# A change to a kernel

A Trainium2 kernel in raw Bass. Each change is traced through the code before it is run; then its result is given, and at the end why.

## The inputs

From the reference program:

~~~python
D_MODEL = 1024
BATCH = 1
SEQ = 1024
DEPTH = 1
DEC_BATCH = 8
DEC_SEQ = 8
PAST_LEN = 8192
PAGE_SIZE = 128
H_A = 4
DK_A = 128
DV_A = 128
CONV_A = 4
CHUNK_A = 64
H_B = 4
DH_B = 128
H_IDX = 8
D_IDX = 64
TOPK_MAX = 256
Q_BLOCK = 128
N_BUCKETS = 32
MAX_DIST = 2048
D_FF = 2816
CONV_F = 3
EPS = 1e-6
QKV_A = H_A * (2 * DK_A + DV_A)
IN_SIZES = (QKV_A, H_A, H_A, H_A * DV_A, 3 * H_B * DH_B, H_IDX * D_IDX, D_IDX, H_IDX, D_MODEL, D_MODEL)
IN_TOTAL = sum(IN_SIZES)
kernel_name = 'hybrid_deltanet_dsa_convffn_step'
_drawn_inputs = setup_inputs
def setup_inputs(seed: int = 0) -> dict:
    key = jax.random.key(seed)
    ks = jax.random.split(key, 32)
    f32 = jnp.float32
    n_pages = PAST_LEN // PAGE_SIZE
    n_used = DEC_BATCH * n_pages
    n_pool = n_used + n_used // 4
    def nrm(k, shape, scale):
        return jax.random.normal(k, shape, f32) * scale
    page_table = jax.random.permutation(ks[0], n_pool)[:n_used].reshape(DEC_BATCH, n_pages).astype(jnp.int32)
    dt = jnp.exp(jax.random.uniform(ks[13], (DEPTH, H_A), f32, math.log(1e-3), math.log(1e-1)))
    return {
        'x_prompt': nrm(ks[1], (BATCH, SEQ, D_MODEL), 1.0),
        'x_sample': nrm(ks[2], (DEC_BATCH, DEC_SEQ, D_MODEL), 1.0),
        'cache_k': nrm(ks[3], (DEPTH, n_pool, PAGE_SIZE, H_B, DH_B), 1.0),
        'cache_v': nrm(ks[4], (DEPTH, n_pool, PAGE_SIZE, H_B, DH_B), 1.0),
        'cache_idx_k': nrm(ks[5], (DEPTH, n_pool, PAGE_SIZE, D_IDX), 1.0),
        'state_a_conv': nrm(ks[6], (DEPTH, DEC_BATCH, CONV_A - 1, QKV_A), 1.0),
        'state_a_rec': nrm(ks[7], (DEPTH, DEC_BATCH, H_A, DK_A, DV_A), 0.1),
        'state_ffn_conv': nrm(ks[8], (DEPTH, DEC_BATCH, CONV_F - 1, 2 * D_FF), 1.0),
        'page_table': page_table,
        'w_in': nrm(ks[9], (DEPTH, D_MODEL, IN_TOTAL), D_MODEL ** -0.5),
        'conv_a_w': nrm(ks[10], (DEPTH, CONV_A, QKV_A), CONV_A ** -0.5),
        'a_log': jnp.log(jax.random.uniform(ks[11], (DEPTH, H_A), f32, 1.0, 16.0)),
        'dt_bias': dt + jnp.log(-jnp.expm1(-dt)),
        'norm_a_g': 1.0 + nrm(ks[12], (DEPTH, DV_A), 0.02),
        'w_proj_a': nrm(ks[14], (DEPTH, H_A * DV_A, D_MODEL), (H_A * DV_A) ** -0.5),
        'w_proj_b': nrm(ks[15], (DEPTH, H_B * DH_B, D_MODEL), (H_B * DH_B) ** -0.5),
        'w_out': nrm(ks[16], (DEPTH, D_MODEL, D_MODEL), D_MODEL ** -0.5),
        'rel_bias': nrm(ks[17], (N_BUCKETS, H_B), 0.5),
        'norm1_g': 1.0 + nrm(ks[18], (DEPTH, D_MODEL), 0.02),
        'norm2_g': 1.0 + nrm(ks[19], (DEPTH, D_MODEL), 0.02),
        'w_up': nrm(ks[20], (DEPTH, D_MODEL, 2 * D_FF), D_MODEL ** -0.5),
        'conv_f_w': nrm(ks[21], (DEPTH, CONV_F, 2 * D_FF), CONV_F ** -0.5),
        'conv_f_b': nrm(ks[22], (DEPTH, 2 * D_FF), 0.02),
        'w_down': nrm(ks[23], (DEPTH, D_FF, D_MODEL), D_FF ** -0.5),
        'final_g': 1.0 + nrm(ks[24], (D_MODEL,), 0.02),
    }
def setup_inputs(seed=0):
    import zlib
    import numpy as np
    out = dict(_drawn_inputs(seed))
    spreads = {}
    factors = {'norm_a_g': 8.0, 'norm2_g': 2.807, 'conv_f_b': 4.082, 'final_g': 8.119, 'rel_bias': 3.41}
    for name, (base, spread) in spreads.items():
        noise = np.random.default_rng([zlib.crc32(name.encode()), seed]).standard_normal(out[name].shape)
        drawn = base * np.exp(spread * noise) if base else spread * noise
        out[name] = __import__('jax').numpy.asarray(drawn.astype(out[name].dtype))
    for name, factor in factors.items():
        out[name] = (out[name] * factor).astype(out[name].dtype)
    return out
~~~

## The kernel

This version passes the check below. Parts that the changes do not touch are left out, as marked.

~~~python
from contextlib import ExitStack
import numpy as np
import concourse.bass as bass
from concourse import mybir
F32 = mybir.dt.float32
F32R = mybir.dt.float32r
BF16 = mybir.dt.bfloat16
I32 = mybir.dt.int32
U32 = mybir.dt.uint32
ALU = mybir.AluOpType
ACT = mybir.ActivationFunctionType
AX = mybir.AxisListType
# ... lines 13 to 39 left out
PR_Z, PR_Q, PR_K, PR_GA, PR_GB, PR_N = 12, 16, 20, 24, 32, 40
# ... lines 41 to 103 left out
def program(nc, a, o, s):
    with ExitStack() as ctx:
# ... lines 106 to 110 left out
        def sem(name):
            phase.append(nc.alloc_semaphore(name))
            return phase[-1]
# ... lines 114 to 118 left out
        def sems(name, n):
            return [sem(f"{name}{k}") for k in range(n)]
        base = sb("base", BASE)
# ... lines 122 to 170 left out
        STG = [at(stg + b * T, T) for b in range(4)]
# ... lines 172 to 224 left out
        SUMSQ, RN1, PARTS = STG[2], STG[3], STG[1]
        assert top[0] <= ARENA, top[0]
        own_a, own_v, own_g, s_const = lasting("own_act"), lasting("own_dve"), lasting("own_pool"), lasting("consts_in")
        s_wix, s_x, s_wsm, s_wixg = sems("idx_weights_in", 4), sems("x_in", 4), sem("small_weights_in"), sem("idx_weights_scaled")
        s_sq, s_sqa1, s_sqmm, s_ln1 = sem("squares"), sem("squares_added"), sem("squares_summed"), sem("squares_log")
        s_std, s_xn, s_sel = sem("deviation"), sem("normed"), sem("selector")
        s_full, s_free = sems("pp_full", 2), sems("pp_free", 2)
# ... lines 232 to 234 left out
        s_pt, s_pix, s_pg = sem("page_table_in"), sem("page_rows"), sems("pages_in", 4)
        s_ktp, s_kte, s_dot, s_dotp = sem("kt_psum"), sems("kt_out", 2), sems("dots_done", 2), sems("dots_psum", 2)
        s_rle, s_cmb, s_sce = sems("relu_out", 2), sems("combined", 2), sem("scores_out")
        s_nk, s_nke = sem("new_scores_psum"), sem("new_scores_out")
        s_load, _, s_sto = sems("weights_in", 2), None, sems("stored", 4)
        s_vps, s_vst, s_vo = sem("v_psum"), sems("v_staged", 2), sems("v_stored", 2)
        s_qks, s_qkp, s_qke, s_qso = sem("qk_sample_in"), sem("qk_sample_psum"), sem("qk_sample_out"), sem("qk_sample_stored")
        s_ptr, s_lists, s_ltp, s_idx = sem("page_rows_in"), sem("lists"), sem("lists_psum"), sem("indices")
        s_lg, s_rpe, s_rpu = sem("prompt_dots"), sems("prompt_relu", 2), sems("prompt_relu_used", 2)
        s_seek, s_cnt, s_low, s_flip = sem("candidates"), sem("candidates_counted"), sem("candidate_too_high"), sem("bits_to_flip")
        s_thr, s_side = sem("thresholds"), sem("sides")
        s_kgi, s_kgm, s_kgu = sems("keys_in", 2), sems("keys_times_queries", 2), sems("keys_summed", 2)
        N_SEEK = BITS + 1
        s_qbc = sems("queries_in", 2)
        s_ci, s_cv, s_cva, s_cvo = sems("conv_in", 3), sem("conv_done"), sem("conv_silu"), sems("conv_stored", 4)
# ... lines 250 to 294 left out
        def thirds_out(act, out, b, func):
            act.activation(out[:, 0:2 * THIRD].rearrange("p (g n) -> p g n", n=THIRD),
                           PP[b][:, 0:1024].rearrange("p (g n) -> p g n", n=512)[:, :, 0:THIRD], func)
            return act.activation(out[:, 2 * THIRD:T], PP[b][:, 1024:1024 + T - 2 * THIRD], func)
# ... lines 299 to 301 left out
        with nc.Block() as block:
            @block.sync
            def _(sp):
# ... lines 305 to 313 left out
                sp.wait_ge(s_free[1], 3)
# ... lines 315 to 317 left out
                with sp.Fori(0, N_A // 2) as i:
                    for b in range(2):
                        for c in range(4):
                            sp.wait_ge(s_free[c % 2], i * 4 + (U0[c % 2] + 2 * b + c // 2 + 1))
                            sp.dma_start(s["PR"][bass.ds(i * 8 + (4 * b + c), 1), :, :].rearrange("o p n -> p (o n)"),
                                         STG[c]).then_inc(s_sto[c], 16)
# ... lines 324 to 328 left out
                sp.dma_start(QKS, s["PR"][PR_Q:PR_Q + 8, :, SEQ:T].rearrange("c p t -> p c t")).then_inc(s_qks, 16)
# ... lines 330 to 341 left out
                for g in range(16):
                    c = g % 4
                    sp.wait_ge(s_gat, g + 1)
                    sp.dma_start(s["PR"][PR_GA + g], STG[c]).then_inc(s_sto[c], 16)
# ... lines 346 to 390 left out
            def _(pe):
                pe.wait_ge(s_const, 32)
                uses = [0, 0]
                def project(b, K, weights, rhs, used=None):
                    n = uses[b] if used is None else used
                    if used is not None or n:
                        pe.wait_ge(s_free[b], n)
# ... lines 398 to 426 left out
                pe.wait_ge(s_free[0], uses[0])
# ... lines 428 to 433 left out
                pe.wait_ge(s_free[0], uses[0])
# ... lines 435 to 467 left out
                pe.wait_ge(s_free[1], uses[1])
# ... lines 469 to 535 left out
                for b in range(2):
                    pe.wait_ge(s_free[b], uses[b])
# ... lines 538 to 541 left out
                    for hh in range(2):
                        last = pe.transpose(BK[7][:, (2 * n + hh) * NS:(2 * n + hh + 1) * NS],
                                            LST[name][0:NS, hh * P:(hh + 1) * P], ident[0:NS, 0:NS])
                last.then_inc(s_ltp, 1)
                def norm_sums(n):
                    pe.wait_ge(s_sqa, n + 1)
                    if n:
                        pe.wait_ge(s_nrt, n)
                    for half in range(2):
                        last = pe.matmul(BK[6 + half], C("ONES"), SQ[n % 4][:, half * 512:(half + 1) * 512], start=True, stop=True)
                    last.then_inc(s_nmp, 1)
                pe.wait_ge(s_idx, 1)
                for g in range(GATES_FIRST, 16):
                    gate_chunk(g)
                    if 0 <= g - ROOT_AFTER < NORMED:
                        norm_sums(g - ROOT_AFTER)
            @block.scalar
            def _(act):
                own = Own(act, own_a)
                act.dma_start(const, a["CONST"]).then_inc(s_const, 16)
                act.dma_start(vec, a["VEC"]).then_inc(s_const, 16)
                for k in range(KD):
                    act.wait_ge(s_x[k // 2], 16)
                    if k >= 2:
                        act.wait_ge(s_sqa1, max(1, k - 2))
                    act.activation(STG[k % 2], X[:, k, :], ACT.Square).then_inc(s_sq, 1)
                act.wait_ge(s_sqmm, 1)
                act.wait_ge(s_const, 32)
                act.activation(STG[0][:, 0:SEQ], psum[:, 3072:4096], ACT.Ln, scale=1.0 / DM, bias=eps).then_inc(s_ln1, 1)
                act.wait_ge(s_sqmm, 2)
                act.activation(STG[0][:, SEQ:T], BK[6][:, 0:NS], ACT.Ln, scale=1.0 / DM, bias=eps).then_inc(s_ln1, 1)
                act.wait_ge(s_ln1, 2)
                act.activation(RN1, STG[0], ACT.Exp, scale=-0.5).then_inc(s_std, 1)
                act.wait_ge(s_full[0], 3)
                thirds_out(act, PARTS, 0, ACT.Copy).then_inc(s_free[0], 1)
                act.wait_ge(s_sm, 1)
                act.activation(smw[:, 0:NT, :], BK[6][:, 0:NT * 16].rearrange("p (t c) -> p t c", c=16), ACT.Copy)
                act.activation(smw[0:NS, NT, :], BK[6][0:NS, NT * 16:(NT + 1) * 16], ACT.Copy)
                act.activation(smw[:, NT + 1, :], BK[6][:, (NT + 1) * 16:(NT + 2) * 16], ACT.Copy).then_inc(s_smc, 1)
                with act.Fori(0, 8) as j:
                    for g in range(4):
                        for bb in range(2):
                            act.wait_ge(s_cmb[bb], j * 4 + g)
                            act.wait_ge(s_dotp[bb], j * 4 + (g + 1))
                            act.activation(RL[bb], BK[2 + bb], ACT.Relu).then_inc(s_rle[bb], 1)
                u = 0
                for i in TILES:
                    L = P * (i + 1)
                    for h in range(HI):
                        if u >= 2:
                            act.wait_ge(s_rpu[u % 2], u // 2)
                        act.wait_ge(s_lg, u + 1)
                        act.activation(RP[u % 2][:, 0:L], psum[:, 1024 * (u % 4):1024 * (u % 4) + L], ACT.Relu,
                                       scale=wabs[:, i, h:h + 1]).then_inc(s_rpe[u % 2], 1)
                        u += 1
                def chunk_out(n):
                    b = n % 2
# ... lines 599 to 605 stand in the diff
                        act.wait_ge(s_vo[t % 2], 16 * (t // 2))
                    act.wait_ge(s_vps, t + 1)
                    act.activation(VST[t % 2][0:n, :], BK[6 + t % 2][0:n, :], ACT.Copy).then_inc(s_vst[t % 2], 1)
                def sample_qk_out(b):
                    act.wait_ge(s_vo[b], 16 * (5 - b))
                    act.wait_ge(s_qkp, b + 1)
                    act.activation(VST[b][0:NS, :], BK[6 + b][0:NS, :], ACT.Copy).then_inc(s_qke, 1)
                def projection_out(n):
                    if n < 4 * N_A:
                        chunk_out(n)
                    elif n < 4 * N_A + NT + 1:
                        values_out(n - 4 * N_A)
                    else:
                        sample_qk_out(n - 4 * N_A - NT - 1)
                def gate_out(g):
                    act.wait_ge(s_sto[g % 4], 16 * (N_A + g // 4))
                    act.wait_ge(s_gp, g + 1)
                    thirds_out(act, STG[g % 4], g % 2, ACT.Sigmoid).then_inc(s_gat, 1)
                def count(step):
                    act.wait_ge(s_seek, step + 1)
                    for i in TILES:
                        last = act.activation(SEEN[i], SCP[i], ACT.Sign, scale=SIGN[:, i:i + 1],
                                              bias=CAND[:, i:i + 1], accum_out=CNT[:, i:i + 1])
                    last.then_inc(s_cnt, 1)
                n = 0
                for step in range(N_SEEK):
                    count(step)
                    for n in range(out_by(step), out_by(step + 1)):
                        projection_out(n)
                for n in range(out_by(N_SEEK), N_OUT):
                    projection_out(n)
                act.wait_ge(s_thr, 1)
                for i in TILES:
                    act.activation(SCP[i], SCP[i], ACT.Sign, scale=-1.0, bias=CAND[:, i:i + 1],
                                   accum_out=CNT[:, i:i + 1]).then_inc(s_side, 1)
                def silu(n):
                    act.wait_ge(s_cv, n + 2)
                    act.activation(CV[n % 4], CV[n % 4], ACT.Silu).then_inc(s_cva, 1)
                    if n < NORMED:
                        if n >= 4:
                            act.wait_ge(s_qkn, n - 3)
                        if n == 3:
                            act.wait_ge(s_qso, 32)
                        act.wait_ge(s_cva, n + 1)
                        act.activation(SQ[n % 4], CV[n % 4], ACT.Square).then_inc(s_sqa, 1)
                def root(n):
                    act.wait_ge(s_nmp, n + 1)
                    act.activation(SQ[n % 4], psum[:, 3072:4096], ACT.Ln, bias=eps).then_inc(s_nrt, 1)
                    act.wait_ge(s_nrt, n + 1)
                    act.activation(SQ[n % 4], SQ[n % 4], ACT.Exp, scale=-0.5).then_inc(s_nme, 1)
                for g in range(GATES_FIRST):
                    gate_out(g)
                silu(0)
                silu(1)
                for g in range(GATES_FIRST, 16):
                    gate_out(g)
                    if 0 <= g - ROOT_AFTER < NORMED:
# ... lines 663 to 667 left out
            def _(dve):
# ... lines 669 to 678 left out
                for k in range(KD):
                    dve.wait_ge(s_wix[k // 2], 16)
                    dve.tensor_scalar(WIX[:, k, :], WIX[:, k, :], V("g1", k), None, ALU.mult).then_inc(s_wixg, 1)
                    if k:
# ... lines 683 to 685 left out
                        dve.tensor_tensor(SUMSQ, STG[0] if k == 1 else SUMSQ, STG[k % 2], ALU.add).then_inc(s_sqa1, 1)
                dve.tensor_reduce(SEL, ident.rearrange("p (g r) -> p r g", g=4)[:, 0:16, :], AX.X, ALU.add).then_inc(s_sel, 1)
                dve.wait_ge(s_std, 1)
                def index_out(c):
# ... lines 690 to 696 left out
                    dve.tensor_tensor(out[:, 2 * THIRD:T], PP[b][:, 1024:1024 + T - 2 * THIRD], RN1[:, 2 * THIRD:T], ALU.mult).then_inc(s_free[b], 1)
# ... lines 698 to 709 left out
                dve.wait_ge(s_free[0], 2)
                dve.wait_ge(s_free[1], 3)
# ... lines 712 to 1019 left out
        BUFS = ["KC", "VC", "R", "D", "GM", "ATT", "BM", "BL0", "BL1", "TI", "UI", "YS", "KBG", "KDC", "VB", "NW", "QD", "VN"]
        TILE = [{n: take(HD) for n in BUFS} for _ in range(2)]
        TILE.append(TILE[0])
        SMALL = [{n: at(take(8), 8) for n in ("GB", "GC", "EX", "GD", "BG")} for _ in range(2)]
        SMALL.append(SMALL[0])
        ST = [at(take(HD), HD) for _ in range(2)]
        OSQ, OZ, ORT, ORN = [[at(TILE[0]["KC"] + (2 * n + b) * T, T) for b in range(2)] for n in range(4)]
        assert 8 * T <= len(BUFS) * HD
        EQ = at(TILE[1]["KC"], N_BUCKETS * P).rearrange("p (m n) -> p m n", m=N_BUCKETS)
        EQR = at(TILE[1]["KC"] + N_BUCKETS * P, N_BUCKETS * P).rearrange("p (m n) -> p m n", m=N_BUCKETS)
        assert 2 * N_BUCKETS * P <= len(BUFS) * HD
        GBJ = at(take(DEC_B * H), DEC_B * H)
        ELS = at(take(DEC_B * H), DEC_B * H)
        KDM = [at(take(HD), HD) for _ in range(2)]
        assert top[0] <= ARENA, top[0]
        s_qkv, s_in = sems("tile_pair_in", 4), sem("tile_pairs_in")
        s_si, s_cvs, s_cvsa, s_coa = sem("sample_conv_in"), sem("sample_conv"), sem("sample_silu"), sem("conv_state_stored")
        s_bkt, s_eq, s_eqr, s_eqd = sem("buckets"), sem("buckets_one_hot"), sem("buckets_biased"), sem("bias_summed")
        s_ort = sems("out_norm_root", 2)
        s_qkn, s_nrt, s_sqa, s_nmp, s_nme = sem("sample_normed"), sem("sample_root"), sem("sample_squares"), sem("sample_sums"), sem("sample_norm")
        s_gexp, s_gabs, s_gate, s_s0 = sem("decay_rate"), sem("gate_abs"), sem("gates"), sem("sample_state_in")
        LEV = [6, 6, 2]
        def stages(lev):
            mid = [(f"y{k}", f"u{k}", f"turn{k}") if k < lev else (f"y{k}", f"u{k}") for k in range(1, lev + 1)]
            return {
                "pe": ["cols", "rows", "beta", "kk", "qk", "kt", "t0", "y1", "vt"] +
                      [n for p in mid for n in p][1:] + ["nw"] + (["ws"] if lev < 6 else []) + ["vn", "o", "s"],
                "dve": ["gb", "cols", "gd", "sub", "min", "st", "bg", "stg", "bm", "u0", "gu", "att", "qd", "kbg", "kd", "vb"] +
                       [f"u{k}" for k in range(1, lev + 1)] + ["s"],
                "act": ["kc", "vc", "ex", "exd", "gm", "er", "t0"] +
                       [n for k in range(1, lev) for n in (f"y{k}", f"turn{k}")] + [f"y{lev}", "nw"] +
                       (["ws"] if lev < 6 else []) + ["vn", "o"],
                "pool": [f"bl{k}" for k in range(lev + 1)] + (["sg"] if lev == 6 else []),
            }
        STAGES = [stages(lev) for lev in LEV]
        DONE = [{e: sem(f"tile{x}_{e}") for e in ("pe", "dve", "act", "pool")} for x in range(3)]
        def await_stage(eng, x, who, stage, i=0):
            st = STAGES[x][who]
            eng.wait_ge(DONE[x][who], i * len(st) + (st.index(stage) + 1))
        def done(x, who, ins):
            ins.then_inc(DONE[x][who], 1)
        def shapes(x):
            n = P if x < 2 else NS
            B = {k: at(v, HD) for k, v in TILE[x].items()}
            mat = {k: v[0:n, 0:H * n].rearrange("p (h i) -> p h i", h=H) for k, v in B.items()}
            tok = {k: v[0:n, :].rearrange("p (h d) -> p h d", h=H) for k, v in B.items()}
            feat = {k: v[:, 0:H * n].rearrange("p (h i) -> p h i", h=H) for k, v in B.items()}
            bank = [BK[(4 * x if x < 2 else 0) + k] for k in range(4)]
            pm = [b[0:n, 0:H * n].rearrange("p (h i) -> p h i", h=H) for b in bank]
            pt = [b[0:n, :].rearrange("p (h d) -> p h d", h=H) for b in bank]
            pf = [b[:, 0:H * n].rearrange("p (h i) -> p h i", h=H) for b in bank]
            return n, mat, tok, feat, bank, pm, pt, pf
        def over_heads(m, n):
            return m.unsqueeze(1).to_broadcast([n, H, n])
        def over_dims(col, n):
            return col.unsqueeze(2).to_broadcast([n, H, DH])
        state = ST[0].rearrange("p (h e) -> p h e", h=H)
# ... lines 1077 to 1083 stand in the diff
            @block.sync
            def _(sp):
                sp.dma_start(SIN, s["PR"][0:A_CH, :, SEQ:T].rearrange("c p t -> p c t")).then_inc(s_si, 16)
                sp.dma_start(SAS, a["SA"]).then_inc(s_si, 16)
                for i in range(4):
                    sp.dma_start(QKV[:, :, 2 * P * i:2 * P * (i + 1)],
                                 s["PR"][0:A_CH, :, 2 * P * i:2 * P * (i + 1)].rearrange("c p t -> p c t")).then_inc(s_qkv[i], 16)
                sp.dma_start(S0, a["S0"]).then_inc(s_s0, 16)
                sp.wait_ge(s_cvs, 1)
                sp.dma_start(o["COA"], COAS).then_inc(s_coa, 16)
                for i in range(4):
                    sp.wait_ge(s_qkv[i], 16)
                    sp.sem_inc(s_in, 1)
                sp.wait_ge(s_coa, 16)
                await_stage(sp, 1, "dve", "s", 3)
                sp.dma_start(o["REC"], state).then_inc(s_rec, 16)
                sp.wait_ge(s_sns, DEC_B)
                sp.dma_start(o["RECS"], S0).then_inc(s_rec, 16)
                for h in range(H):
                    if h >= 2:
                        sp.wait_ge(s_on[h % 2], h // 2)
                    sp.dma_start(OZ[h % 2], s["PR"][PR_Z + h]).then_inc(s_z[h % 2], 16)
                sp.wait_ge(s_rec, 32)
            @block.gpsimd
            def _(pool):
                own = Own(pool, own_g, counts["pool"])
                def blocks_of_level(x, lev, i):
                    n, mat, _, _, _, _, _, _ = shapes(x)
                    await_stage(pool, x, "dve", "bm", i)
                    if lev == 2:
                        await_stage(pool, x, "dve", "u0", i)
                    elif lev > 2:
                        await_stage(pool, x, "pe", f"y{lev - 2}", i)
                    done(x, "pool", pool.tensor_tensor(mat[f"BL{lev % 2}"], mat["BM"], over_heads(C(f"L{lev}", n, n), n), ALU.mult))
                with pool.Fori(0, NT // 2) as i:
                    for lev in range(LEV[0] + 1):
                        for x in range(2):
                            blocks_of_level(x, lev, i)
                    for x in range(2):
                        if x == 0:
                            pool.wait_ge(DONE[1]["dve"], i * len(STAGES[1]["dve"]))
                        else:
                            await_stage(pool, 0, "dve", "s", i)
                        await_stage(pool, x, "act", "ex", i)
                        done(x, "pool", pool.tensor_tensor(decayed, state, over_dims(SMALL[x]["EX"][:, 4:8], P), ALU.mult))
                for lev in range(LEV[2] + 1):
                    blocks_of_level(2, lev, 0)
                pool.wait_ge(s_eq, 1)
                def biased(h):
                    if h:
                        pool.wait_ge(s_eqd, h)
                    pool.tensor_tensor(EQR, EQ, V("rb", h * N_BUCKETS, N_BUCKETS).unsqueeze(2).to_broadcast([P, N_BUCKETS, P]),
                                       ALU.mult).then_inc(s_eqr, 1)
                biased(0)
                biased(1)
                pool.wait_ge(s_els, 1)
                await_stage(pool, 2, "pe", "o")
# ... lines 1141 to 1147 left out
            def _(pe):
# ... lines 1149 to 1316 left out
                for h in range(H):
                    b = h % 2
                    pe.wait_ge(s_osq[b], h // 2 + 1)
# ... lines 1320 to 1325 left out
            def _(act):
# ... lines 1327 to 1335 left out
                act.activation(QKV[:, :, SEQ:T], CVS.rearrange("p c b t -> p c (b t)"), ACT.Silu).then_inc(s_cvsa, 1)
# ... lines 1337 to 1342 left out
                def loads(x, i, cols, cols_v):
                    _, _, _, feat, _, _, _, _ = shapes(x)
                    alone(act)
                    done(x, "act", act.activation(feat["KC"], cols, ACT.Copy))
                    done(x, "act", act.activation(feat["VC"], cols_v, ACT.Copy))
# ... lines 1348 to 1355 left out
                    done(x, "act", act.activation(mat["GM"], mat["D"], ACT.Exp))
                    await_stage(act, x, "dve", "sub", i)
                    done(x, "act", act.activation(feat["R"], pf[1], ACT.Exp))
                def copy_out(x, i, stage, dst, src, scale=1.0):
                    await_stage(act, x, "pe", stage, i)
                    if stage == "o":
                        alone(act)
                    done(x, "act", act.activation(dst, src, ACT.Copy, scale=scale))
                act.wait_ge(s_qkn, 1)
                with act.Fori(0, NT // 2) as i:
                    for x in range(2):
                        act.wait_ge(DONE[1]["pe"], i * len(STAGES[1]["pe"]))
                        act.wait_ge(DONE[x]["dve"], i * len(STAGES[x]["dve"]))
                        act.wait_ge(s_in, i + 1)
                        tile = bass.ds(i * 2 * P + x * P, P)
                        loads(x, i, QKV[:, H:2 * H, tile], QKV[:, 2 * H:3 * H, tile])
                    for x in range(2):
                        exponents(x, i)
                    for x in range(2):
                        _, mat, _, feat, _, pm, _, pf = shapes(x)
                        copy_out(x, i, "t0", mat["TI"], pm[1])
                    for lev in range(1, LEV[0] + 1):
                        for x in range(2):
                            _, mat, _, _, _, pm, _, _ = shapes(x)
                            copy_out(x, i, f"y{lev}", mat["YS"], pm[0])
                        if lev < LEV[0]:
                            for x in range(2):
                                _, mat, _, _, _, pm, _, _ = shapes(x)
                                copy_out(x, i, f"turn{lev}", mat["TI"], pm[1])
                    for x in range(2):
                        _, _, _, feat, _, _, _, pf = shapes(x)
                        copy_out(x, i, "nw", feat["NW"], pf[3], -1.0)
                    for x in range(2):
                        _, _, tok, feat, _, _, pt, pf = shapes(x)
                        copy_out(x, i, "vn", tok["VN"], pt[0])
                        copy_out(x, i, "o", OA[:, :, bass.ds(i * 2 * P + x * P, P)], pf[1])
                x = 2
                for y in range(2):
                    act.wait_ge(DONE[y]["pe"], 4 * len(STAGES[y]["pe"]))
                    act.wait_ge(DONE[y]["dve"], 4 * len(STAGES[y]["dve"]))
                _, mat, tok, feat, _, pm, pt, pf = shapes(x)
                loads(x, 0, QKV[:, H:2 * H, SEQ:T], QKV[:, 2 * H:3 * H, SEQ:T])
                exponents(x, 0)
                act.wait_ge(s_elp, 1)
                act.activation(ELS, BK[7][:, 0:DEC_B * H], ACT.Exp).then_inc(s_els, 1)
                copy_out(x, 0, "t0", mat["TI"], pm[1])
                copy_out(x, 0, "y1", mat["YS"], pm[0])
                copy_out(x, 0, "turn1", mat["TI"], pm[1])
                copy_out(x, 0, "y2", mat["YS"], pm[0])
                copy_out(x, 0, "nw", feat["NW"], pf[3], -1.0)
                copy_out(x, 0, "ws", feat["YS"], pf[0])
                copy_out(x, 0, "vn", tok["VN"], pt[1])
                copy_out(x, 0, "o", OA[:, :, SEQ:T], pf[2])
                await_stage(act, x, "act", "o")
                act.wait_ge(s_sns, DEC_B)
                for h in range(H):
                    b = h % 2
# ... lines 1413 to 1420 stand in the diff
                    act.activation(ORT[b], PP[b][:, 0:T], ACT.Ln, scale=1.0 / DH, bias=eps).then_inc(s_ort[b], 1)
                    act.wait_ge(s_ort[b], h // 2 + 1)
                    act.activation(ORN[b], ORT[b], ACT.Exp, scale=-0.5).then_inc(s_one[b], 1)
            @block.vector
            def _(dve):
                own = Own(dve, own_v, counts["dve"])
                own(dve.tensor_tensor(G, smw[:, 0:NT + 1, 12:16], V("dtb", 0, H).unsqueeze(1).to_broadcast([P, NT + 1, H]), ALU.add))
                own.settle()
                dve.scalar_tensor_tensor(out=GT1, in0=G, scalar=-1.0, in1=G, op0=ALU.mult, op1=ALU.max).then_inc(s_gabs, 1)
                dve.wait_ge(s_gabs, 1)
                own(dve.tensor_scalar(G, G, 0.0, None, ALU.max))
                dve.wait_ge(s_gexp, 2)
                own.settle()
                own(dve.tensor_tensor(G, G, GT1, ALU.add))
                own.settle()
                own(dve.scalar_tensor_tensor(out=G, in0=G, scalar=-1.0, in1=EXPA.unsqueeze(1).to_broadcast([P, NT + 1, H]),
                                             op0=ALU.mult, op1=ALU.mult))
                dve.wait_ge(s_si, 32)
                own(dve.tensor_copy(CIS.rearrange("p c b t -> p (c b) t")[:, :, 3:11], SIN.rearrange("p c (b t) -> p (c b) t", t=DEC_T)))
                own(dve.tensor_copy(CIS.rearrange("p c b t -> p (c b) t")[:, :, 0:3], SAS.rearrange("p c (b t) -> p (c b) t", t=3)))
                own.settle()
                own(dve.tensor_copy(COAS[:, :, 3:27].rearrange("p c (b t) -> p c b t", t=3), CIS[:, :, :, 8:11]))
                taps = V("wa", 0, 4 * A_CH).rearrange("p (c j) -> p c j", j=4)
                for j in range(4):
                    w = taps[:, :, j:j + 1].unsqueeze(3).to_broadcast([P, A_CH, DEC_B, DEC_T])
                    own(dve.tensor_tensor(CVT if j else CVS, CIS[:, :, :, j:j + DEC_T], w, ALU.mult))
                    if j:
                        own.settle()
                        own(dve.tensor_tensor(CVS, CVS, CVT, ALU.add))
                        own.settle()
                own(dve.memset(state, 0.0))
                last = dve.tensor_copy(GBJ[0:NS, :].rearrange("p (b h) -> p b h", h=H), C("BEQ", NS)[:, 0:DEC_B].unsqueeze(2).to_broadcast([NS, DEC_B, H]))
                last.then_inc(s_cvs, 1)
                dve.wait_ge(s_cvs, 1)
                gbj = GBJ[0:NS, :].rearrange("p (b h) -> p b h", h=H)
                dve.tensor_tensor(gbj, gbj, G[0:NS, NT, :].unsqueeze(1).to_broadcast([NS, DEC_B, H]), ALU.mult).then_inc(s_gbj, 1)
                dve.wait_ge(s_nme, 1)
                dve.wait_ge(s_cvsa, 1)
                dve.tensor_tensor(QKV[:, 0:NORMED, SEQ:T], QKV[:, 0:NORMED, SEQ:T], SQS[1].rearrange("p (c t) -> p c t", t=NS),
                                  ALU.mult).then_inc(s_qkn, 1)
                dve.wait_ge(s_qkn, 1)
                own.settle()
                def gate_columns(x, i, tile):
                    sm, n = SMALL[x], shapes(x)[0]
                    done(x, "dve", dve.tensor_scalar(sm["GB"][0:n, :].rearrange("p (k h) -> p k h", h=H),
                                                     GATES[0:n, :, tile, :].rearrange("p k o h -> p k (o h)"), 1.0, None, ALU.mult))
                def decays(x, i):
                    n, mat, tok, feat, bank, pm, pt, pf = shapes(x)
                    sm = SMALL[x]
                    await_stage(dve, x, "pe", "cols", i)
                    done(x, "dve", dve.tensor_copy(sm["GC"][0:n, :], bank[0][0:n, 0:2 * H]))
                    await_stage(dve, x, "dve", "cols", i)
                    done(x, "dve", dve.tensor_tensor(sm["GD"][0:n, 0:H], sm["GC"][0:n, H:2 * H], sm["GC"][0:n, 0:H], ALU.subtract))
                    await_stage(dve, x, "pe", "rows", i)
                    done(x, "dve", dve.tensor_tensor(mat["D"], pm[1][0:n], sm["GC"][0:n, 0:H].unsqueeze(2).to_broadcast([n, H, n]), ALU.subtract))
                    await_stage(dve, x, "dve", "sub", i)
                    done(x, "dve", dve.tensor_scalar(mat["D"], mat["D"], 0.0, None, ALU.min))
# ... lines 1478 to 1530 left out
                        first_inverse(x, i)
                    for x in range(2):
                        attention(x, i, QKV[:, 0:H, bass.ds(i * 2 * P + x * P, P)])
                    for x in range(2):
                        keys(x, i)
                    for x in range(2):
                        values(x, i)
                    for lev in range(1, LEV[0] + 1):
                        for x in range(2):
                            doubling(x, i, lev)
                    for x in range(2):
                        await_stage(dve, x, "pe", "s", i)
                        await_stage(dve, x, "pool", "sg", i)
                        done(x, "dve", dve.tensor_tensor(state, decayed, shapes(x)[6][2], ALU.add))
                own(dve.memset(BKT, 0.0))
                n0 = own.n
                with dve.Fori(0, N_BUCKETS - 1) as m:
                    dve.wait_ge(own_v, m + n0)
                    dve.scalar_tensor_tensor(out=BKT, in0=dist_t, scalar=const[:, bass.ds(m + C_AT["THR"], 1)], in1=BKT,
                                             op0=ALU.is_ge, op1=ALU.add).then_inc(own_v, 1)
                own.n = n0 + N_BUCKETS - 1
                dve.tensor_scalar(MNG, dist_t, 0.0, NEG, ALU.is_lt, ALU.mult).then_inc(s_bkt, 1)
                x = 2
                n, mat, tok, feat, bank, pm, pt, pf = shapes(x)
                for y in range(2):
                    for e in ("pe", "act", "dve"):
                        dve.wait_ge(DONE[y][e], 4 * len(STAGES[y][e]))
                gate_columns(x, 0, slice(NT, NT + 1))
                decays(x, 0)
                couplings(x, 0)
                first_inverse(x, 0)
                attention(x, 0, QKV[:, 0:H, SEQ:T])
                keys(x, 0)
                values(x, 0)
                dve.wait_ge(s_bkt, 1)
                dve.tensor_tensor(EQ, BKT.unsqueeze(1).to_broadcast([P, N_BUCKETS, P]),
                                  C("THR")[:, N_BUCKETS:2 * N_BUCKETS].unsqueeze(2).to_broadcast([P, N_BUCKETS, P]), ALU.is_equal).then_inc(s_eq, 1)
                def sum_bias(h):
                    dve.wait_ge(s_eqr, h + 1)
                    dve.tensor_reduce(SBI.rearrange("p (h n) -> p h n", h=H)[:, h, :], EQR.rearrange("p m n -> p n m"), AX.X,
                                      ALU.add).then_inc(s_eqd, 1)
                doubling(x, 0, 1)
                doubling(x, 0, 2)
                sum_bias(0)
                sum_bias(1)
                await_stage(dve, x, "dve", "kd")
                dve.wait_ge(s_coa, 16)
                for b in range(DEC_B + 2):
                    if b < DEC_B:
                        if b >= 2:
                            dve.wait_ge(s_sps, b - 1)
                        dve.tensor_scalar(KDM[b % 2][0:NS, :], at(TILE[x]["KDC"], HD)[0:NS, :], C("BEQ", NS)[:, b:b + 1], None,
                                          ALU.mult).then_inc(s_kdm[b % 2], 1)
                    if b >= 2:
                        k = b - 2
                        dve.wait_ge(s_sps, k + 1)
                        dve.wait_ge(s_s0d, k + 1)
# ... lines 1588 to 1594 stand in the diff
                    dve.tensor_tensor(OA[:, h, :], OA[:, h, :], ORN[b], ALU.mult).then_inc(s_on[b], 1)
                    if h in (0, 1):
                        sum_bias(h + 2)
                dve.wait_ge(s_eqd, H)
                for f in range(2):
                    lgv = lgs.rearrange("p (q f h) -> p f q h", f=2, h=H)[:, f]
                    own(dve.scalar_tensor_tensor(out=lgv, in0=lgv, scalar=ASCALE, in1=SBI.rearrange("p (h f q) -> p f q h", h=H, f=2)[:, f],
                                                 op0=ALU.mult, op1=ALU.add))
                    own.settle()
                    own(dve.tensor_tensor(lgv, lgv, MNG.rearrange("p (f q) -> p f q", f=2)[:, f].unsqueeze(2).to_broadcast([P, NS, H]), ALU.add))
                for b in range(2):
                    dve.wait_ge(s_on[b], 2)
                counts["dve"] = own.n
        end_phase()
        top[0] = work2
        QF = at(take(H * T), H * T).rearrange("p (h t) -> p h t", h=H)
        KF = at(take(H * T), H * T).rearrange("p (h t) -> p h t", h=H)
        bias_at, v_at = take(H * SEQ), take(NT * HD)
        BIAS = at(bias_at, H * SEQ).rearrange("p (h j) -> p h j", h=H)
        VT = at(v_at, NT * HD).rearrange("p (t n) -> p t n", n=HD)
        VSN = at(take(HD), HD)
        VG = [at(take(4096), 4096).rearrange("p (n d) -> p n d", d=HD) for _ in range(2)]
        ISC2 = [at(take(8), 8, I32) for _ in range(2)]
        PDM2 = at(take(4), 4)
        LG = [at(take(REV), REV) for _ in range(3)]
        PTB = [at(take(SEQ), SEQ).rearrange("p (k n) -> p k n", n=P) for _ in range(2)]
        NM, RS = at(take(6), 6), at(take(6), 6)
        SPT = at(take(HD), HD)
        PNT = at(take(H * NS), H * NS)
        SRW = TOPK + DEC_T
        SR = at(take(H * SRW), H * SRW)[0:NS, :].rearrange("p (h k) -> p h k", h=H)
        TOES, HOT = LG[0:2], LG[2]
        RELB = at(take(H), H)
        lo = slice(0, NS)
        NX = at(take(H * NS), H * NS)[lo, :].rearrange("p (h b t) -> p h b t", h=H, b=DEC_B)
        BN = at(take(H * 64), H * 64)[lo, :].rearrange("p (h t m) -> p h t m", h=H, t=DEC_T)
        BNR = at(take(H * DEC_T), H * DEC_T)[lo, :].rearrange("p (h t) -> p h t", h=H)
        DQ = at(take(DEC_T), DEC_T)[lo, :]
        SM4 = at(take(8), 8)[lo, :]
        SVR = [at(take(2 * P), 2 * P) for _ in range(2)]
        HEAD_ROW = ident.rearrange("p (h r) -> p h r", r=NS // 2)[:, :, 0]
        assert top[0] <= ARENA, top[0]
        s_rel, s_qkf, s_toep, s_toc, s_toe = sem("bias_rows_in"), sem("q_k_in"), sem("bias_psum"), sem("bias_row"), sems("bias_row_stored", 2)
        s_bt, s_kps, s_nd = sem("bias_and_values_in"), sem("k_stored"), sem("new_dots")
        s_srp, s_sx, s_se, s_sp = sem("sample_rows"), sem("sample_shifted"), sem("sample_exp"), sem("sample_probs")
        s_ptp, s_pt2, s_nv, s_nvc = sem("sample_probs_psum"), sem("sample_probs_by_key"), sem("new_values"), sem("new_values_out")
        s_vgi, s_vgu = sems("values_in", 2), sems("values_used", 2)
        s_lgp, s_lgr, s_mx, s_ex, s_pn = sem("logits_psum"), sem("logits_read"), sem("maximum"), sem("exp_done"), sem("probs")
        s_tp, s_tc, s_ov, s_oc = sem("probs_transposed"), sem("probs_by_key"), sem("out_psum"), sem("out_copied")
        s_svz, s_svp, s_sve, s_svd = sem("sample_rows_cleared"), sem("sample_row_values"), sem("sample_rows_out"), sem("sample_values_by_dim")
        STEPS = [(i, h) for i in range(NT) for h in range(H)]
        NU = len(STEPS)
        with nc.Block() as block:
            @block.sync
            def _(sp):
                sp.dma_start(HOT[0:N_BUCKETS, :], a["HOT"]).then_inc(s_rel, 16)
                sp.dma_start(RELB[0:N_BUCKETS, :], a["RELB"]).then_inc(s_rel, 16)
                sp.dma_start(QF, s["PR"][PR_Q:PR_Q + H].rearrange("c p t -> p c t")).then_inc(s_qkf, 16)
# ... lines 1653 to 1760 left out
            def _(act):
                for h in range(H):
# ... lines 1763 to 1765 left out
                    act.activation(TOES[h % 2], PP[h % 2][:, 0:REV], ACT.Copy).then_inc(s_toc, 1)
# ... lines 1767 to 1769 left out
                act.activation(SPT, BK[0], ACT.Copy)
                act.activation(PNT[0:NS, :], BK[1][0:NS, 0:H * NS], ACT.Copy).then_inc(s_pt2, 1)
                act.wait_ge(s_nv, 1)
                act.activation(OB[:, :, SEQ:T], BK[7][:, 0:H * NS].rearrange("p (h q) -> p h q", h=H), ACT.Copy).then_inc(s_nvc, 1)
                for u in range(NU + 2):
# ... lines 1775 to 1780 left out
                    if 1 <= u <= NU:
# ... lines 1782 to 1788 left out
                        act.activation(SVR[v % 2], BK[7][:, 0:2 * P], ACT.Copy).then_inc(s_sve, 1)
# ... lines 1790 to 1793 left out
                        act.activation(PTB[v % 2].rearrange("p k n -> p (k n)")[:, 0:L], psum[:, 2048:2048 + L], ACT.Copy).then_inc(s_tc, 1)
                    if u >= 2:
# ... lines 1796 to 1798 left out
                        act.activation(OB[:, h, i * P:(i + 1) * P], BK[6][:, 0:P], ACT.Copy).then_inc(s_oc, 1)
# ... lines 1800 to 1903 left out
        with ExitStack() as stage:
# ... lines 1905 to 1934 left out
            s_raw, s_sgi, s_mg = sems("merge_weights_in", 4), sems("gates_in", 2), sem("merged")
            s_x1 = sems("x_again", 4)
            s_mf, s_me = sems("merge_full", 2), sems("merge_free", 2)
# ... lines 1938 to 1941 left out
            s_wu, s_wh, s_wl = sems("up_weights_in", 2), sems("up_weights_high", 2), sems("up_weights_low", 2)
            s_f, s_e = sems("up_full", 2), sems("up_free", 2)
            s_sf, s_cg, s_cvv, s_sl, s_h, s_ho = sem("ffn_state_in"), sems("gate_conv", 2), sems("value_conv", 2), sems("gate_silu", 2), sems("hidden", 2), sems("hidden_stored", 2)
# ... lines 1945 to 1952 left out
            with nc.Block() as block:
# ... lines 1954 to 2057 left out
                def _(act):
                    def high_merge(w):
# ... lines 2060 to 2063 left out
                        act.activation(WPP[0][w % 2], raw_chunk(w), ACT.Copy).then_inc(s_mwh, 1)
                    def high_input(k):
                        act.activation(INP[0][:, k, :], OAB[:, k, :], ACT.Copy).then_inc(s_ih, 1)
                    def high_weights(b, chunk):
                        for half in range(2):
                            act.wait_ge(s_wu[half], chunk * 16 + 16)
                            act.activation(WUP[0][b][:, 4 * half:4 * half + 4, :], WU[half], ACT.Copy).then_inc(s_wh[half], 1)
# ... lines 2071 to 2075 left out
                    def high_tokens(k):
# ... lines 2077 to 2080 left out
                        act.activation(XP[0][:, k, :], X1[:, k, :], ACT.Copy, scale=V("g2", k)).then_inc(s_xh, 1)
# ... lines 2082 to 2111 left out
                    def gate_silu(i, b, more):
# ... lines 2113 to 2118 left out
                        act.activation(CVG[b], CVG[b], ACT.Silu, bias=vec[:, bass.ds(i * 2 + (VEC["bf"] + b), 1)]).then_inc(s_sl[b], 1)
# ... lines 2120 to 2238 left out
        with ExitStack() as stage:
# ... lines 2240 to 2247 left out
            s_hi, s_wd = sems("hidden_in", 5), sems("down_weights_in", 2)
            s_hh, s_hl, s_wh, s_wl, s_used = sems("hidden_high", 2), sems("hidden_low", 2), sems("down_high", 2), sems("down_low", 2), sems("parts_used", 2)
            s_f, s_e = sems("down_full", 2), sems("down_free", 2)
            s_q, s_s, s_r, s_y, s_yo = sems("squares3", 2), sems("squares_added3", 2), sem("norm3"), sem("y"), sem("y_stored")
            with nc.Block() as block:
# ... lines 2253 to 2300 left out
                def _(act):
                    def high(r, k):
                        b = k % 2
                        act.wait_ge(s_used[b], r * HALF + k // 2)
                        act.activation(WDP[0][b], WD[k // HALF][:, k % HALF, :], ACT.Copy).then_inc(s_wh[b], 1)
                        act.activation(HP[0][b], HH[:, k, :], ACT.Copy).then_inc(s_hh[b], 1)
# ... lines 2307 to 2443 left out
~~~

## The check

Each version is built for the chip and then run in the instruction-level simulator with its race detector on. The run must end, and the outputs must be finite and agree with the reference within bounds. A version can fail by a data race, a semaphore race, a deadlock, NaN or inf, wrong values, a read of memory that it has not written, or a refusal by the build. The simulator fills memory that was never written with NaN and refuses most reads of bytes that still belong to an earlier tile.

## Change 1, to the kernel above

~~~diff
--- before.py
+++ after.py
@@ -599,7 +599,7 @@
                     if n >= 4:
                         act.wait_ge(s_sto[n % 4], 16 * (n // 4))
                     act.wait_ge(s_full[b], U0[b] + n // 2 + 1)
-                    thirds_out(act, STG[n % 4], b, ACT.Copy).then_inc(s_free[b], 1)
+                    thirds_out(act, STG[n % 4], b, ACT.Silu if PR_Z <= n < PR_Q else ACT.Copy).then_inc(s_free[b], 1)
                 def values_out(t):
                     n = P if t < NT else NS
                     if t >= 2:
@@ -1077,7 +1077,7 @@
         decayed = ST[1].rearrange("p (h e) -> p h e", h=H)
         s_kdm, s_kdu, s_sps, s_sns = sems("keys_by_batch", 2), sems("keys_by_batch_used", 2), sem("states_psum"), sem("states_new")
         s_gbj, s_els, s_elp, s_s0d = sem("decay_by_batch"), sem("decay_exp"), sem("decay_psum"), sem("states_decayed")
-        s_rec, s_z, s_zs = sem("states_stored"), sems("z_in", 2), sems("z_silu", 2)
+        s_rec, s_z = sem("states_stored"), sems("z_in", 2)
         s_osq, s_onp, s_one = sems("out_squares", 2), sems("out_norm_psum", 2), sems("out_norm", 2)
         s_on = sems("out_normed", 2)
         with nc.Block() as block:
@@ -1413,8 +1413,6 @@
                     if h >= 2:
                         act.wait_ge(s_onp[b], h // 2)
                     act.activation(OSQ[b], OA[:, h, :], ACT.Square).then_inc(s_osq[b], 1)
-                    act.wait_ge(s_z[b], 16 * (h // 2 + 1))
-                    act.activation(OZ[b], OZ[b], ACT.Silu).then_inc(s_zs[b], 1)
                     if h >= 2:
                         act.wait_ge(s_on[b], h // 2)
                     act.wait_ge(s_onp[b], h // 2 + 1)
@@ -1588,7 +1586,9 @@
                         dve.tensor_tensor(S0[:, k, :, :], S0[:, k, :, :], BK[4 + k % 2].rearrange("p (h e) -> p h e", h=H), ALU.add).then_inc(s_sns, 1)
                 for h in range(H):
                     b = h % 2
-                    dve.wait_ge(s_zs[b], h // 2 + 1)
+                    if h == 0:
+                        await_stage(dve, x, "act", "o")
+                    dve.wait_ge(s_z[b], 16 * (h // 2 + 1))
                     own(dve.scalar_tensor_tensor(out=OA[:, h, :], in0=OA[:, h, :], scalar=V("gn"), in1=OZ[b], op0=ALU.mult, op1=ALU.mult))
                     dve.wait_ge(s_one[b], h // 2 + 1)
                     own.settle()
~~~

### Trace

1. Hunks, in order.
 - `chunk_out`: the function passed to `thirds_out` becomes `ACT.Silu` for n = 12..15. It touches PP[b], STG[n % 4] and s_free[b].
 - Semaphores: the pair `s_zs` is gone.
 - Scalar queue, head loop: the wait on `s_z[b]` and the in-place Silu of `OZ[b]` with its increment of `s_zs[b]` are removed.
 - Vector queue, head loop: `s_zs[b]` is replaced by a wait on stage "o" at h = 0 and by `s_z[b] >= 16 * (h // 2 + 1)`.

2. Does chunk n land in PR row n? The sync loop stores `STG[c]` to row `i * 8 + (4 * b + c)` after `s_free[c % 2]` reaches `i * 4 + U0 + 2b + c//2 + 1`. For n = 8i + 4b + c this is U0 + n//2 + 1, the count that chunk n produces. Chunk 12 is i=1, b=1, c=0: row 12, STG[0]. Chunk 15 is row 15, STG[3]. Chunk 11 (last of q/k/v) and chunk 16 (first of PR_Q) keep Copy. The four rows are exactly `PR_Z + h`, h = 0..3, all T columns, because both activations in `thirds_out` take `func`.

3. Is Silu on these operands legal? ScalarE may read PSUM and write SBUF. n is a Python integer in `projection_out`, so the choice is made at build time. Sign and Silu alternating may cost table loads; the Trainium skill says a load is placed before each activation that needs one. The stored value is silu(z), which is what the old code made later from z. The increment stays on the second activation. This hunk holds for the printed readers of PR_Z.

4. Is OZ loaded before it is read, and not overwritten early? Sync issues `OZ[h % 2]` with `s_z[h % 2]` +16. The vector queue waits 16 for h = 0, 1 and 32 for h = 2, 3. The load for h = 2 waits on `s_on[0] >= 1`, which is incremented by the multiply by ORN, after `own.settle()` has followed the instruction that read OZ[0]. Two loads on one semaphore are therefore never in flight together. OZ closes.

5. What else did `s_zs` carry? On the scalar queue the old order was `act.activation(OSQ[b], OA[:, h, :], ACT.Square)`, then Silu incrementing `s_zs[b]`. ScalarE is a strict FIFO, so the old vector wait came after the Square of the same head had been passed. The vector instruction behind that wait is `out=OA[:, h, :], in0=OA[:, h, :]`, an in-place rewrite of the Square's input. Is that read still ordered before the write?

6. h = 0. Scalar side: `await_stage(act, x, "act", "o")`, `s_sns >= DEC_B`, then Square reads OA[:, 0, :]. Vector side: its last addition into S0 brings s_sns to 8; then it waits for stage "o" and `s_z[0] >= 16`, then writes OA[:, 0, :].
 Stage "o" is incremented by the copy that writes OA, before the Square. It orders the production of OA with the rewrite, not the Square's read. `s_z[0]` comes from a DMA that sync issues after `s_sns >= 8` and the RECS start; sync never waits on the Square. So neither wait has the Square in its past.

7. Does a later wait close it? `dve.wait_ge(s_one[b], h // 2 + 1)` does follow the Square through s_osq, PE, s_onp, Ln and Exp, but it stands after the in-place write and protects only the multiply by ORN. `own.settle()` concerns the vector engine's own counter. `s_osq` is waited on by PE in the printed code, not here.

8. h = 1: the vector queue has passed `s_one[0] >= 1`, the Exp of head 0, which precedes Square(1) on the scalar queue. `s_z[1] >= 16` adds nothing. Open too. h = 2: `s_one[1] >= 1` and `s_z[0] >= 32`; Square(2) follows Exp(1) on the scalar queue and nothing signals its end. h = 3 likewise follows `s_one[0] >= 2`, Exp(2). All four heads are open.

9. Could it hang? The scalar queue's remaining waits are on s_onp and s_on, and the vector's on s_z and s_one; s_z needs s_on of head h-2 only. No cycle arises.

10. Weighing: the moved Silu and the OZ handshake hold. The removed semaphore also separated ScalarE's Square read of OA[:, h, :] from VectorE's in-place write, and no printed wait replaces it. If the write wins, the norm takes squares of gated values, but the unordered pair exists on every schedule and a race detector should report it first. The forecast is a data race on OA.

Verdict before the run: it fails with a data race (chance of passing: 4 in 100).

### Result

The version failed with a data race.

~~~text
RaceCondition: Single-core race (core 0)
WRITE(base) without proper synchronization with prior op READ(base) which is Activation instruction #647, but this WRITE is only synchronized with Activation instructions through #646.
Prior Instruction I-4998 : ACT Activation wait:S[states_new]>=8 out=[dt.float32@rest_set+17264:[[37999, 128], [1, 1088]]] in=[dt.float32@base_set+6297:[[15001, 128], [1, 1088]], 0, 1, 0] func=ActivationFunctionType.Square  update:S[out_squares0]++1
Current Instruction I-5375 : DVE TensorScalarPtr wait:S[z_in0]>=16 out=[dt.float32@base_set+6297:[[15001, 128], [1, 1088]]] in=[dt.float32@base_set+6297:[[15001, 128], [1, 1088]], dt.float32@base_set+2456:[[15001, 128], [1, 1]], dt.float32@rest_set+19440:[[37999, 128], [1, 1088]]] op0=AluOpType.mult reverse0=False op1=AluOpType.mult reverse1=False apply_transpose=False is_tensor_scalar_addr=False is_scalar_tensor_tensor=True is_tensor_tensor_scan=False negate_second_output=False  update:S[own_dve]++1
~~~

## Trying a fix

Steps 5 to 8 found this fault. Prior I-4998, the Square that updates `out_squares0`, reads `base_set+6297`; current I-5375 rewrites it behind `z_in0` >= 16. Activation #647 is unordered because VectorE is ordered only through #646. The Square's own `s_osq[b]` supplies the missing order for every head.

~~~diff
--- before.py
+++ after.py
@@ -1589,4 +1589,5 @@
                     if h == 0:
                         await_stage(dve, x, "act", "o")
+                    dve.wait_ge(s_osq[b], h // 2 + 1)
                     dve.wait_ge(s_z[b], 16 * (h // 2 + 1))
                     own(dve.scalar_tensor_tensor(out=OA[:, h, :], in0=OA[:, h, :], scalar=V("gn"), in1=OZ[b], op0=ALU.mult, op1=ALU.mult))
~~~

Squares of heads 0 and 2 bring `s_osq[0]` to 1 and 2, those of heads 1 and 3 bring `s_osq[1]` to 1 and 2, so each rewrite follows its own Square. The later Square on each semaphore waits for `s_onp[b]`, hence for the earlier count. No wait cycle appears, since the old Silu followed the same Square. A fault in a left-out reader of the z rows remains a small risk. Chance of passing: 93 in 100.

The patched version passed the check.

The simulator's pass, with no chip run, confirms that the `s_osq[b]` wait cures the race; it shows nothing of each head's wait alone. The rewrite again cannot overlap its Square, as before the change. The forecast's "hence for the earlier count" guesses at the left-out PE lines that update `s_onp`. The stage "o" wait is now redundant. Moving the `s_one[b]` wait above the rewrite is another place to mend.

## Why change 1 failed

The overview page of the Trainium skill gives the deciding rule: engines run in parallel unless a semaphore orders them, and unsynchronised access to the same memory is a real hazard. Before the change, the `s_zs[b]` wait protected these lines, because its Silu stood after the Square on the scalar queue. A chip could square values already gated; whether timing would make it happen is not run.

The trace in hindsight. The forecast was right. Steps 5 to 7 decided it: the read and the in-place write, then each remaining wait tested, with `s_one` found after the write. The message confirms head 0. Heads 1 to 3, argued in step 8, are likely but not named; the repair waits for all four. Step 8's "nothing signals its end" is too wide: Square(2) increments `s_osq[0]`, but the vector queue of change 1 does not wait on it.

Recounted: chunks 12 to 15 go to rows 12 to 15, `s_z` needs 16, 16, 32, 32, and `s_osq` needs 1, 1, 2, 2. The list of waits in step 9 is incomplete: in the head loop the scalar queue also waits on `s_ort[b]`, and the vector queue on `s_eqr` through `sum_bias`. Steps 2 to 4 and the conclusion of step 9 are supported by the patched version, which keeps the moved Silu, the `s_z` wait and the stage "o" wait and passes in the simulator. Step 7 on PE's use of `s_osq` rests on a printed wait.

To carry over. When a producer instruction and its semaphore are removed from one engine's queue, list the earlier instructions on that queue whose completion the old wait also implied, and check that each of their reads is still ordered before a consumer's write to the same bytes, and each of their writes before a consumer's read or write of them, by a wait of its own or through other waits.
